# A change to a kernel

A Trainium2 kernel in raw Bass. Each change is traced through the code before it is run; then its result is given, and at the end why.

## The inputs

From the reference program:

~~~python
D_MODEL = 1024
BATCH = 1
SEQ = 256
DEPTH = 2
N_A_LAYERS = DEPTH // 2
N_B_LAYERS = DEPTH - N_A_LAYERS
D_FF = 2816
RWKV_HEAD = 64
RWKV_HEADS = D_MODEL // RWKV_HEAD
LORA_DECAY = 64
LORA_AAA = 64
LORA_GATE = 160
RWKV_LN_EPS = 64e-5
N_SHIFT_MIX = 6
DIFF_HEAD = 64
DIFF_HEADS = D_MODEL // (2 * DIFF_HEAD)
DIFF_V_HEAD = 2 * DIFF_HEAD
Q_BLOCK = 128
NORM_EPS = 1e-6
SUBLN_EPS = 1e-5
DEPTH_2 = 1
CHUNK = 64
HEAD_DIM = 64
RMS_EPS = 1e-6
NEG_INF = -1e30
SWA_Q_HEADS = 8
SWA_KV_HEADS = 2
SWA_GROUP = SWA_Q_HEADS // SWA_KV_HEADS
SWA_WINDOW = 128
SWA_WINDOW_CHUNKS = SWA_WINDOW // CHUNK
SWA_KEYS = (SWA_WINDOW_CHUNKS + 1) * CHUNK
SWA_WIDTH = SWA_Q_HEADS * HEAD_DIM
SWA_KV_WIDTH = SWA_KV_HEADS * HEAD_DIM
SB_HEADS = 8
SB_WIDTH = SB_HEADS * HEAD_DIM
SB_BLOCK = 128
N_BRANCHES = 2
IN_WIDTH = SWA_WIDTH + 2 * SWA_KV_WIDTH + 3 * SB_WIDTH + N_BRANCHES * D_MODEL
PEER_HEADS = 8
PEER_N_KEYS = 128
PEER_N_EXPERTS = PEER_N_KEYS * PEER_N_KEYS
PEER_QUERY_DIM = 256
def setup_inputs(seed=0):
    out = dict(first_inputs(seed))
    for name, value in second_inputs(seed + 1).items():
        if name != "x":
            out[name + "_2"] = value
    return out
def setup_inputs(seed=0):
    import zlib
    import numpy as np
    out = dict(_drawn_inputs(seed))
    spreads = {}
    factors = {'mix_norm': 2.719,
     'rwkv_w1': 4.083,
     'rwkv_w2': 4.118,
     'rwkv_a0': 2.799,
     'rwkv_k_k': 5.094,
     'rwkv_k_a': 4.238,
     'rwkv_ln_g': 4.64,
     'rwkv_ln_b': 3.757,
     'kv_norm': 3.61,
     'k_norm': 4.727,
     'diff_q_norm': 4.956,
     'diff_subln': 5.141,
     'mix_norm_gain_2': 3.862,
     'gate_bias_2': 2.985,
     'swa_q_gain_2': 8.0,
     'swa_k_gain_2': 8.0,
     'swa_sinks_2': 6.143,
     'ffn_norm_gain_2': 15.98}
    for name, (base, spread) in spreads.items():
        noise = np.random.default_rng([zlib.crc32(name.encode()), seed]).standard_normal(out[name].shape)
        drawn = base * np.exp(spread * noise) if base else spread * noise
        out[name] = jnp.asarray(drawn.astype(out[name].dtype))
    for name, factor in factors.items():
        out[name] = (out[name] * factor).astype(out[name].dtype)
    return out
~~~

## The kernel

This version passes the check below. Parts that the changes do not touch are left out, as marked.

~~~python
import math
from contextlib import ExitStack
import numpy as np
import concourse.bass as bass
import concourse.mybir as mybir
from concourse.alu_op_type import AluOpType as ALU
F32 = mybir.dt.float32
F32R = mybir.dt.float32r
U32 = mybir.dt.uint32
BF16 = mybir.dt.bfloat16
ACT = mybir.ActivationFunctionType
AX = mybir.AxisListType
P = 128
T = 256
TB = T // P
D = 1024
KC = D // P
FF = 2816
FC = FF // P
UNIT = 2048
TILE = 1024
RAW_SLOTS = 4
SLOTS = 3
BANK = 512
HEADS = 16
HD = 64
DH = 8
KEYS = 128
# ... lines 29 to 39 left out
FFN_TILES = 3 * FC
# ... lines 41 to 45 left out
    out, at = {}, 0
# ... lines 47 to 50 left out
FIRST, N_TILES = offsets(STAGES)
# ... lines 52 to 67 left out
    def mark(self, *keys, by=1):
        self.count += by
        for key in keys:
            self.values[key] = self.count
        return self.semaphore, by
    def at(self, key):
        return self.semaphore, self.values[key] if key in self.values else self.first_time()
# ... lines 75 to 87 left out
def across(ap, n):
    return ap.unsqueeze(1).to_broadcast([P, n, ap.shape[1]])
def by_head(ap, width=HD):
    return ap.rearrange("p (h i) -> p h i", i=width)
def col(k, name, n=0, size=KC):
    a = COL_AT[name][0] + n * size
    return k.cols[:, a:a + size]
# ... lines 95 to 108 left out
def load_tile(k, n):
    sync, slot = k.sync, n % RAW_SLOTS
    if n >= RAW_SLOTS:
        last = n - RAW_SLOTS
        sync.wait_ge(*(k.tile_used.at(last) if unsplit(last) else low_made(k, last)))
# ... lines 114 to 116 left out
def split_high(k, upto):
    scalar = k.scalar
    while k.high_at < min(upto, N_TILES):
        n = k.high_at
        if unsplit(n):
            k.high_at += 1
            continue
        scalar.wait_ge(*k.landed[n % RAW_SLOTS].at(n))
        if n >= SLOTS:
            scalar.wait_ge(*k.tile_used.at(n - SLOTS))
        scalar.activation(k.high[:, n % SLOTS, :], k.raw[:, n % RAW_SLOTS, :], ACT.Copy).then_inc(
            *k.tile_high_made.mark(n))
        k.high_at += 1
def split_low(k, upto):
    vector = k.vector
    while k.low_at < min(upto, N_TILES):
        n = k.low_at
        if not on_pool(n) and not unsplit(n):
            vector.wait_ge(*k.tile_high_made.at(n))
            vector.tensor_tensor(k.low[:, n % SLOTS, :], k.raw[:, n % RAW_SLOTS, :],
                                 k.high[:, n % SLOTS, :].bitcast(F32), ALU.subtract).then_inc(*k.tile_low_made.mark(n))
        k.low_at += 1
# ... lines 139 to 147 left out
def take(k):
    n = k.taken
    k.taken += 1
    k.tensor.wait_ge(*low_made(k, n))
    return n, (k.high[:, n % SLOTS, :], k.low[:, n % SLOTS, :])
# ... lines 153 to 157 left out
def bank(k, name, emptied, key):
    b = k.bank_order[k.bank_turn % len(k.bank_order)]
    k.bank_turn += 1
    if k.bank_emptied[b]:
        before, at = k.bank_emptied[b]
        k.tensor.wait_ge(*before.at(at))
# ... lines 164 to 169 stand in the diff
    return k.psum[:, k.bank_of.get(name, 0), :]
def products(k, out, still, moving, first, last):
    k.tensor.matmul(out, still[0], moving[0], start=first, stop=False)
    k.tensor.matmul(out, still[0], moving[1], start=False, stop=False)
    return k.tensor.matmul(out, still[1], moving[0], start=False, stop=last)
def part(pair, *index):
    return (pair[0][index], pair[1][index])
EVERY = slice(None)
def block(tb):
    return slice(tb * P, (tb + 1) * P)
def half_of(n):
    return slice(n * BANK, (n + 1) * BANK)
def feature_major(k, ps, src, ready=None, passed=None):
    n, pair = take(k)
    pair = tuple(t.rearrange("p (k n) -> p k n", k=KC) for t in pair)
# ... lines 185 to 187 left out
        ins = products(k, ps, part(pair, EVERY, c, EVERY), part(src, EVERY, c, EVERY), c == 0, c == KC - 1)
        if passed:
            passed(c, ins)
    ins.then_inc(*k.tile_used.mark(n))
    return n
def feature_major_side_by_side(k, ps, both, ready=None):
# ... lines 194 to 200 left out
        ins = k.tensor.matmul(ps, high[:, c, :], both[:, c, :, :], start=(c == 0), stop=(c == KC - 1),
                              skip_group_check=True)
        if c == 0:
            k.tensor.matmul(ps[:, 0:T], low[:, c, :], both[:, c, 0, :], start=False, stop=False, skip_group_check=True)
    ins.then_inc(*k.tile_used.mark(n))
def tensor_features(k, stage, src, ready=None):
    first, end = FIRST[stage]
    for g in range((end - first) // 2):
        ps = bank(k, (stage, g), k.features_out, (stage, g))
# ... lines 210 to 212 left out
def tensor_tokens(k, stage, src, out, ready=None, chunks=KC, first=0, width=BANK, after={}):
    at, end = FIRST[stage]
    rows = TILE // width
    for g in range((end - at) * rows // chunks):
        ps = [bank(k, (stage, tb, g), out, (stage, tb, g)) for tb in range(TB)]
        for c0 in range(0, chunks, rows):
            n, pair = take(k)
            pair = tuple(t.rearrange("p (k n) -> p k n", k=rows) for t in pair)
            for tb in range(TB):
                for c in range(rows):
                    if ready:
                        ready(tb, first + c0 + c)
                    ins = products(k, ps[tb][:, 0:width], part(src, EVERY, first + c0 + c, block(tb)),
                                   part(pair, EVERY, c, EVERY), c0 + c == 0, c0 + c == chunks - 1)
                if tb == 0 and c0 + rows == chunks:
                    ins.then_inc(*k.bank_summed.mark((stage, tb, g)))
            ins.then_inc(*k.tile_used.mark(n))
        ready = None
        if g in after:
            after[g]()
def turn(k, ps, src, n=4):
    for c in range(n):
        ins = k.tensor.transpose(ps[:, c * P:(c + 1) * P], src[:, c * P:(c + 1) * P], k.ident)
# ... lines 236 to 239 left out
    after = NORMS[s]
    return k.x_loaded[tb].at("x") if after is None else k.x_updated.at((after, tb, half))
def scalar_norm(k, s, xn, whole, ahead, parts=True):
    scalar = k.scalar
    for tb in range(TB):
# ... lines 245 to 252 left out
    scalar.activation(xn[:, 1, :], k.x[:, 1, :], ACT.Copy, scale=k.small[:, 1:2]).then_inc(
        *k.scaled_by_scalar.mark((s, 1)))
    for tb in range(TB if parts else 0):
# ... lines 256 to 259 left out
def vector_norm(k, s, xn, whole, gain, ahead, parts=True):
    vector = k.vector
    for tb in range(TB):
# ... lines 263 to 271 left out
    def low(tb, half):
        chunks = slice(4 * half, 4 * half + 4)
        vector.wait_ge(*k.h_high_made.at((s, tb, half)))
        vector.tensor_tensor(k.hT[1][:, chunks, block(tb)], whole[:, chunks, block(tb)],
                             k.hT[0][:, chunks, block(tb)].bitcast(F32), ALU.subtract).then_inc(
                                 *k.h_low_made.mark((s, tb, half)))
    for i, (tb, half) in enumerate(pieces):
# ... lines 279 to 289 left out
    for tb in range(TB):
# ... lines 291 to 295 left out
    for tb in range(TB):
# ... lines 297 to 314 left out
def tensor_x(k, s):
    waits = [bool(e) and e[0] is k.x_updated and e[1][2] == 1 for e in k.bank_emptied]
    use_banks(k, sorted((4, 5, 6, 7, 0, 1, 2, 3), key=lambda b: waits[b]))
    for c in range(KC):
        ps = bank(k, ("x", s, c), k.h_low_made, (s, c))
        for tb in range(TB):
# ... lines 321 to 324 left out
def scalar_x(k, s, ahead, to=None):
    scalar, to = k.scalar, to or k.hT
    def squares(half):
        for tb in range(TB if s != "ffn10" else 0):
# ... lines 329 to 334 left out
    for c in range(KC):
        scalar.wait_ge(*k.x_turned.at((s, c)))
        scalar.activation(to[0][:, c, :], result(k, ("x", s, c))[:, 0:T], ACT.Copy, scale=gain_of(k, s, c)).then_inc(
# ... lines 338 to 347 left out
    for tb in range(TB if s != "ffn10" else 0):
# ... lines 349 to 356 left out
    for tb in range(TB):
        k.pool.wait_ge(*k.mean_made.at((s, tb)))
        k.pool.tensor_tensor(root(k, tb), root(k, tb), k.minus_half[:, 0:1], ALU.pow).then_inc(*k.root_made.mark((s, tb)))
def vector_diagonal(k, s, diagonal):
    for tb in range(TB):
        k.vector.wait_ge(*root_known(k, s, tb))
        k.vector.tensor_scalar(half_root(k, tb), root(k, tb), 0.5, None, ALU.mult)
        k.vector.tensor_scalar(diagonal[:, block(tb)], k.ident, root(k, tb), None, ALU.mult).then_inc(
            *k.root_spread.mark((s, "diagonal")))
def tensor_spread_root(k, s, ones, diagonal):
    ps = bank(k, (s, "root"), k.low_sum_out, (s, "root"))
# ... lines 368 to 372 left out
def x_by_feature(k, s):
    return lambda c: k.tensor.wait_ge(*k.h_low_made.at((s, c)))
def x_by_token(k, s):
    return lambda tb, c: tb or k.tensor.wait_ge(*k.h_low_made.at((s, c)))
def h_by_token(k, s):
    def ready(tb, c):
        if c % 4 == 0:
            k.tensor.wait_ge(*k.h_low_made.at((s, tb, c // 4)))
    return ready
def vector_add(k, stage, tile):
    vector = k.vector
    for g in range(2):
        split_low(k, tile(g) + SLOTS)
        for tb in range(TB):
            vector.wait_ge(*(k.tile_used.at(tile(g)) if tb else k.bank_summed.at((stage, tb, g))))
            xs = k.x[:, tb, half_of(g)]
            vector.tensor_tensor(xs, result(k, (stage, tb, g)), xs, ALU.add).then_inc(
                *k.x_updated.mark((stage, tb, g), (NAMED_AFTER[stage], tb, g)))
# ... lines 391 to 397 left out
        n, pair = take(k)
# ... lines 399 to 403 left out
        for tb, half in ((0, 0), (1, 0), (0, 1), (1, 1)):
# ... lines 405 to 418 left out
    for tb in range(TB):
# ... lines 420 to 449 left out
def vector_ffn(k, s):
# ... lines 451 to 477 left out
    last = base + FFN_TILES - 1
    split_low(k, last + SLOTS - 1)
    for tb, half in ((0, 0), (1, 0), (0, 1), (1, 1)):
# ... lines 481 to 484 left out
def rwkv_rooms(k):
# ... lines 486 to 489 left out
    r.update(
# ... lines 491 to 496 left out
        sums=late[:, 0, :], centred=late[:, 1, :], p_in=u(0), p_inv=u(14),
# ... lines 498 to 524 left out
def four(g, tb=0):
# ... lines 526 to 549 left out
def tensor_rwkv(k):
# ... lines 551 to 558 left out
        ps = bank(k, name, k.lora_hidden, name)
# ... lines 560 to 565 left out
    pair = (("lora_w", 3, slice(0, 64)), ("lora_a", 4, slice(64, P)))
    ps = [bank(k, name, k.lora_hidden, name) for name, _, _ in pair]
# ... lines 568 to 570 left out
        for i, (name, n, rows) in enumerate(pair):
# ... lines 572 to 578 left out
        ps = [bank(k, (name, c), k.lora_out, (name, c)) for name, _, _ in pair]
# ... lines 580 to 584 left out
    ps = bank(k, "norms", k.key_norm, "largest")
# ... lines 586 to 588 left out
        ins = tensor.matmul(ps[0:HEADS, 0:T], r["sel"][:, c, :], r["square"][:, c * T:(c + 1) * T], start=(c == 0),
                            stop=(c == KC - 1))
# ... lines 591 to 596 left out
    for tb in range(TB):
# ... lines 598 to 605 left out
        ps = bank(k, ("spread", c), k.key_normed, c)
# ... lines 607 to 611 left out
        ps = bank(k, ("w_r", g), k.scaled, ("r", g))
# ... lines 613 to 621 left out
    for g in range(2):
        if g:
            tensor_bonus(k)
        ps = [bank(k, ("w_v", tb, g), k.v_out, ("w_v", tb, g)) for tb in range(TB)]
        for c0 in range(0, KC, 2):
# ... lines 627 to 630 left out
            for tb in range(TB):
                for c in range(2):
                    still, last = values[:, c0 + c, block(tb)], c0 + c == KC - 1
# ... lines 634 to 644 left out
    ps = bank(k, "bonus", k.scaled, "bonus")
    tensor.wait_ge(*k.rk_made.at("rk"))
    tensor.wait_ge(*k.key_norm.at("bonus_sel"))
    for tb in range(TB):
# ... lines 649 to 655 left out
        for i, c0 in enumerate((0, 4)):
# ... lines 657 to 660 left out
def tensor_w_o(k):
    tensor, first = k.tensor, FIRST["w_o"][0]
# ... lines 663 to 670 left out
    for g in range(2):
        ps = [bank(k, ("w_o", tb, g), k.x_updated, ("w_o", tb, g)) for tb in range(TB)]
        for c0 in range(0, KC, 2):
            if (g, c0) not in early:
                n, pair = take(k)
                early[g, c0] = n, tuple(t.rearrange("p (k n) -> p k n", k=2) for t in pair)
                last = pass_tile(ps[0], early[g, c0][1], 0, c0)
# ... lines 678 to 690 left out
    ps = bank(k, ("turned y", tb, half), k.y_low_made, (tb, half))
# ... lines 692 to 696 left out
        ps = [bank(k, (kind, tb, 2 * gg + h), taken_out, (kind, tb, 2 * gg + h)) for h in range(2)]
# ... lines 698 to 709 left out
    for tb in range(TB):
        ps = [bank(k, ("X5", tb, beta), out[tb], ("X5", tb, beta)) for beta in range(2)]
# ... lines 712 to 719 left out
    for tb in range(TB):
        ps = [bank(k, ("TIT5", tb, beta), out[tb], ("TIT5", tb, beta)) for beta in range(2)]
# ... lines 722 to 742 left out
        ps = bank(k, ("X6", 0, half), out[0], ("X6", 0, half))
# ... lines 744 to 749 left out
        ps = bank(k, ("X6", 1, half), out[1], ("X6", 1, half)), bank(k, ("TIT6", 0, half), out[0], ("TIT6", 0, half))
# ... lines 751 to 758 left out
        ps = bank(k, ("TIT6", 1, half), out[1], ("TIT6", 1, half))
# ... lines 760 to 797 left out
    def add(ps, half, term, first=False, last=False):
# ... lines 799 to 808 left out
        ps = per_head("w", tb, half)
# ... lines 810 to 822 left out
        ps = per_head("y", tb, half)
# ... lines 824 to 833 left out
        ps = bank(k, "state", k.state_made, "S0")
# ... lines 835 to 900 left out
    more = [None, (3, 0), (3, 1), (4, 0), (4, 1), (5, 0), (5, 1), None]
# ... lines 902 to 919 left out
        ins = vector.tensor_tensor_scan(r["sums"][:, cols], r["keep"], r["sig"][:, cols], 0.0, ALU.mult, ALU.add)
    ins.then_inc(*k.decays.mark("sums"))
    vector.wait_ge(*k.decays.at("sums"))
    vector.tensor_copy(mid, blk(r["sums"])[:, :, P // 2 - 1])
    vector.tensor_copy(end, blk(r["sums"])[:, :, P - 1]).then_inc(*k.decays.mark("ends"))
# ... lines 925 to 951 left out
    vector.scalar_tensor_tensor(out=a_s[:, :, 0], in0=a_s[:, :, 0], scalar=-1.0, in1=r["first"], op0=ALU.mult, op1=ALU.mult)
# ... lines 953 to 957 left out
        cols, ps = half_of(g), result(k, ("w_r", g))
# ... lines 959 to 989 left out
        step = r["scratch"][:, 0:below * so_far].rearrange("p (i c) -> p i c", c=so_far)
# ... lines 991 to 1029 left out
    S0, ps = r["S0"], result(k, "state")
# ... lines 1031 to 1129 left out
def scalar_rwkv(k):
# ... lines 1131 to 1142 left out
    def evac_k(g):
        split_high(k, first_k + 2 * g + 1 + SLOTS)
        scalar.wait_ge(*k.tile_used.at(first_k + 2 * g + 1))
        ps = result(k, ("w_k", g))
        scalar.activation(r["kT"][:, 2 * g:2 * g + 2, :], ps.rearrange("p (c t) -> p c t", t=T), ACT.Copy)
        for i in range(2):
            c = 2 * g + i
            ins = scalar.activation(r["kk"][:, c, :], ps[:, i * T:(i + 1) * T], ACT.Identity,
                                    scale=col(k, "k_k")[:, c:c + 1])
# ... lines 1152 to 1181 left out
    for c in range(KC):
        ins = scalar.activation(r["rate"][:, c * T:(c + 1) * T], r["aT"][:, c, :], ACT.Identity,
                                scale=col(k, "k_a")[:, c:c + 1], bias=r["one_less_k_a"][:, c:c + 1])
# ... lines 1185 to 1189 left out
    for tb in range(TB):
# ... lines 1191 to 1197 left out
    scalar.activation(r["carry_scale"], r["carry_scale"], ACT.Exp, scale=-DECAY).then_inc(*k.decayed.mark("carry"))
    split_high(k, first_r + 4 + SLOTS)
    scalar.wait_ge(*k.scaled.at("k'"))
    for tb in range(TB):
# ... lines 1202 to 1206 left out
    for quarter in range(QUARTERS):
        if quarter == 2:
            split_high(k, first_r + 5 + SLOTS)
        rows = rows_of(quarter)
        ins = scalar.activation(r["diagonal"][rows, :, :], r["MT"][rows, :, rows], ACT.Copy)
    ins.then_inc(*k.mt_made.mark("diagonal"))
    for g in range(2):
        scalar.wait_ge(*k.tile_used.at(first_v + 4 * g + 3))
        for tb in range(TB):
            scalar.activation(r["v_tok"][:, tb, half_of(g)], result(k, ("w_v", tb, g)), ACT.Copy).then_inc(
                *k.v_out.mark(("w_v", tb, g)))
        if g == 0:
            scalar.wait_ge(*k.small_turned.at("TI"))
            for quarter in range(2):
                rows = rows_of(quarter)
# ... lines 1222 to 1277 left out
def pool_rwkv(k):
# ... lines 1279 to 1281 left out
    pool.wait_ge(*k.decays.at("sums"))
# ... lines 1283 to 1294 left out
    for quarter in (2, 3, 0, 1):
        rows = rows_of(quarter)
        pool.tensor_copy(r["TIT"][rows, :, rows], r["turned"][rows, :, :].rearrange("p i q -> p q i")).then_inc(
            *k.small_copied.mark("TIT"))
        pool.wait_ge(*k.small_copied.now())
    for tb in range(TB):
        pool_factors(k, tb)
    for tb in range(TB):
# ... lines 1303 to 1337 left out
def kv_rooms(k):
    r = k.room["kv"]
    scratch, shared = r["scratch"], r["shared"]
    r.update(whole=fm(scratch[:, 0, :]), xn=tm(scratch[:, 1, :]), k_tok=tm(scratch[:, 2, :]), square=scratch[:, 0, 0:BANK],
             kT=fm(shared[:, 0, :]), v_tok=tm(shared[:, 1, :]))
# ... lines 1343 to 1345 left out
def tensor_kv(k):
    r = k.room["kv"]
    tensor_x(k, "kv")
    def turn_keys(g):
        for tb in range(TB):
            ps = bank(k, ("keys", tb, g), k.keys_made, (tb, g))
            k.tensor.wait_ge(*k.keys_normed.at((tb, g)))
            turn(k, ps, r["piece"](tb, g)).then_inc(*k.keys_turned.mark((tb, g)))
    tensor_tokens(k, "w_kv", k.hT, k.kv_out, x_by_token(k, "kv"), after={2: lambda: turn_keys(0), 3: lambda: turn_keys(1)})
def scalar_kv(k):
    scalar, r, first = k.scalar, k.room["kv"], FIRST["w_kv"][0]
    scalar_x(k, "kv", first + SLOTS)
    for g in range(4):
        last = first + 4 * g + 3
        split_high(k, last + SLOTS)
        scalar.wait_ge(*k.tile_used.at(last))
        for tb in range(TB):
            dst = (r["k_tok"] if g < 2 else r["v_tok"])[:, tb, half_of(g % 2)]
            scalar.wait_ge(*root_known(k, "kv", tb))
            scalar.activation(dst, result(k, ("w_kv", tb, g)), ACT.Copy, scale=root(k, tb)).then_inc(
                *k.kv_out.mark(("w_kv", tb, g)))
def vector_kv(k):
    vector, r, first = k.vector, k.room["kv"], FIRST["w_kv"][0]
    vector_x(k, "kv", first + SLOTS)
    def sums(g):
        for tb in range(TB):
            vector.wait_ge(*k.kv_out.at(("w_kv", tb, g)))
            vector_square_sum(k, r["piece"](tb, g), 8, 1e-6, r["square"], r["ss"](tb, g), k.keys_summed, (tb, g))
    def scale(g):
        for tb in range(TB):
            vector_scale_heads(k, r["piece"](tb, g), r["ss"](tb, g), k.keys_root, (tb, g), k.keys_normed)
    def take_out(g):
        for tb in range(TB):
            vector.wait_ge(*k.keys_turned.at((tb, g)))
            vector.tensor_scalar(r["kT"][:, 4 * g:4 * g + 4, block(tb)],
                                 result(k, ("keys", tb, g)).rearrange("p (c t) -> p c t", t=P), col(k, "k_norm", 0, 1), 1.0,
                                 ALU.mult, ALU.mult).then_inc(*k.keys_made.mark((tb, g)))
    vector.wait_ge(*k.h_low_made.now())
# ... lines 1384 to 1393 left out
    split_low(k, first + 15 + SLOTS - 1)
# ... lines 1395 to 1399 left out
        for tb in range(TB):
            pool_root(k, r["ss"](tb, g), 8, k.keys_summed, (tb, g), k.keys_root)
def diff_rooms(k):
    r = k.room["diff"]
    u = lambda i: r["arena"][:, i, :]
    r.update(whole=fm(u(0)), xn=tm(u(1)), q_tok=tm(u(1)), o_tok=tm(u(1)), square=u(2)[:, 0:BANK], qT=fm(u(4)),
             turned=lambda n: u(9)[:, (n % 4) * BANK:(n % 4) * BANK + BANK], work=lambda n: u(5 + n % 4), lam=u(3)[:, 0:4 * HD],
             pairs=u(3)[:, BANK:BANK + 2 * HD], sums=k.small[:, 16:18], neg_lam=k.small[:, 18:19],
             subln=k.small[:, 19:20], stat=lambda n: k.small[:, 128 + 8 * (n % 4):136 + 8 * (n % 4)])
    r["piece"] = lambda tb, g: r["q_tok"][:, tb, half_of(g)]
    r["ss"] = lambda tb, g: k.small[:, 64 + 16 * tb + 8 * g:72 + 16 * tb + 8 * g]
    r["out_square"] = lambda tb: u(2)[:, half_of(tb)]
# ... lines 1412 to 1417 stand in the diff
def sync_diff(k):
    sync, r, A = k.sync, k.room["diff"], k.A
    sync.wait_ge(*k.tile_used.at(FIRST["ffn10"][1] - 1))
    a = CONST_AT["causal_dist"][0]
    sync.dma_start(r["dist"][:, :], A["consts"][:, a:a + 3 * P]).then_inc(*k.loaded["dist"].mark("dist", by=16))
    lam = A["lam"]
    sync.dma_start(r["lam"], bass.AP(lam.tensor, lam.offset, [[0, P], [1, lam.shape[1]]])).then_inc(
        *k.loaded["lam"].mark("lam", by=16))
def tensor_diff(k):
# ... lines 1427 to 1448 stand in the diff
        weights = r["work"](n)[:, 2 * T:2 * T + (qb + 1) * P]
        ps = bank(k, ("turned", n), k.turned_out, n)
        tensor.wait_ge(*k.weights_made.at(n))
        turn(k, ps, weights, qb + 1).then_inc(*k.weights_turned.mark(n))
    def values(n):
        h, qb = DIFF_UNITS[n]
        ps = bank(k, ("values", n), k.attended, n)
        tensor.wait_ge(*k.turned_out.at(n))
        for c in range(qb + 1):
            ins = tensor.matmul(ps[:, 0:P], r["turned"](n)[:, c * P:(c + 1) * P], shared["v_tok"][:, c, h * P:(h + 1) * P],
                                start=(c == 0), stop=(c == qb))
        ins.then_inc(*k.values_done.mark(n))
    def turn_out(half):
        for tb in range(TB):
# ... lines 1463 to 1497 stand in the diff
        for m in range(2):
            ins = scalar.activation(s[:, m, :], s[:, m, :], ACT.Exp, bias=st[:, m:m + 1], accum_out=st[:, 2 + m:3 + m])
        ins.then_inc(*k.softened.mark(n))
    def turned(n):
        h, qb = DIFF_UNITS[n]
        scalar.wait_ge(*k.weights_turned.at(n))
        scalar.activation(r["turned"](n)[:, 0:(qb + 1) * P], result(k, ("turned", n))[:, 0:(qb + 1) * P], ACT.Copy).then_inc(
            *k.turned_out.mark(n))
    def take_out(n):
        h, qb = DIFF_UNITS[n]
        scalar.wait_ge(*k.values_done.at(n))
        scalar.activation(r["o_tok"][:, qb, h * P:(h + 1) * P], result(k, ("values", n))[:, 0:P], ACT.Copy).then_inc(
            *k.attended.mark(n))
    def out_high(half):
        for tb in range(TB):
# ... lines 1513 to 1519 stand in the diff
        if 0 <= step - 4 < units:
# ... lines 1521 to 1531 stand in the diff
    lam, done = r["lam"].rearrange("p (a b i) -> p a b i", a=2, b=2), k.lam_steps
    pairs = r["pairs"].rearrange("p (a i) -> p a i", a=2)
    vector.wait_ge(*k.loaded["lam"].at("lam"))
    vector.tensor_tensor(pairs, lam[:, :, 0, :], lam[:, :, 1, :], ALU.mult).then_inc(*done.mark())
    vector.wait_ge(*done.now())
    vector.tensor_reduce(r["sums"], pairs, AX.X, ALU.add).then_inc(*done.mark("sums"))
    vector.tensor_scalar(r["subln"], col(k, "subln", 0, 1), 1.0 - LAM_INIT, None, ALU.mult).then_inc(*done.mark("subln"))
    def sums(g):
        for tb in range(TB):
            vector.wait_ge(*k.q_out.at(("diff_w_q", tb, g)))
            vector_square_sum(k, r["piece"](tb, g), 8, 1e-6, r["square"], r["ss"](tb, g), k.keys_summed, ("q", tb, g))
# ... lines 1543 to 1567 stand in the diff
        keys, slope = (qb + 1) * P, 2.0 ** (-8.0 * (h + 1) / DH)
        s, st = diff_scores(k, n), r["stat"](n)
        vector.wait_ge(*k.scores_done.at(n))
        if n >= 4:
            vector.wait_ge(*k.weights_turned.at(n - 4))
        for m in range(2):
            vector.scalar_tensor_tensor(out=s[:, m, :], in0=r["dist"][:, qb * P:qb * P + keys], scalar=slope,
                                        in1=result(k, ("scores", n, m))[:, 0:keys], op0=ALU.mult, op1=ALU.add).then_inc(
                                            *k.scores_out.mark((n, m)))
        vector.wait_ge(*k.scores_out.now())
        vector.tensor_reduce(st[:, 0:2], s, AX.X, ALU.max, negate=True).then_inc(*k.scores_out.mark((n, "top")))
    def weigh(n):
        h, qb = DIFF_UNITS[n]
        s, st, made = diff_scores(k, n), r["stat"](n), k.weights_made
        vector.wait_ge(*k.softened.at(n))
        vector.reciprocal(st[:, 4:6], st[:, 2:4]).then_inc(*made.mark())
# ... lines 1584 to 1586 left out
        vector.scalar_tensor_tensor(out=r["work"](n)[:, 2 * T:2 * T + (qb + 1) * P], in0=s[:, 0, :], scalar=st[:, 4:5],
                                    in1=s[:, 1, :], op0=ALU.mult, op1=ALU.add).then_inc(*made.mark(n))
    def out_norm(half):
        for tb in range(TB):
            vector.wait_ge(*k.attended.at(8 * half + 7))
            vector_square_sum(k, r["o_tok"][:, tb, half_of(half)], 4, 1e-5, r["out_square"](tb), r["out_ss"](tb, half),
                              k.out_summed, (tb, half), width=P)
    def out_scale(half):
        for tb in range(TB):
            vector_scale_heads(k, r["o_tok"][:, tb, half_of(half)], r["out_ss"](tb, half), k.out_root, (tb, half),
                               k.out_normed, width=P)
    def out_low(half):
        chunks = slice(4 * half, 4 * half + 4)
        for tb in range(TB):
            vector.wait_ge(*k.out_high_made.at((tb, half)))
            vector.scalar_tensor_tensor(out=k.hT[1][:, chunks, block(tb)],
# ... lines 1603 to 1624 stand in the diff
    for g in range(2):
        for tb in range(TB):
            pool_root(k, r["ss"](tb, g), 8, k.keys_summed, ("q", tb, g), k.keys_root)
    for half in range(2):
        for tb in range(TB):
# ... lines 1630 to 1634 left out
    r.update(window=m[:, 0:3 * P], before=m[:, 3 * P:6 * P], before_neg=m[:, 6 * P:9 * P], bias=u(0), sinks=k.small[:, 16:24],
             ones=u(9)[:, 0:P], diagonal=u(9)[:, P:P + T], root=u(9)[:, P + T:P + 2 * T], q_a=tm(u(1))[:, :, 0:BANK],
             kv_a=u(2)[:, 0:2 * T].rearrange("p (b c) -> p b c", b=TB),
             k_dup=u(2)[:, 2 * T:4 * T].rearrange("p (b g d i) -> p b g d i", b=TB, g=2, d=2),
             qbT=fm(u(3))[:, 0:4, :], kbT=fm(u(3))[:, 4:8, :], v_b=u(4)[:, 0:D].rearrange("p (b c) -> p b c", b=TB),
             gates=[u(5), u(6)], qaT=fm(u(7))[:, 0:4, :], kaT=fm(u(7))[:, 4:6, :], square=u(8)[:, 0:BANK],
# ... lines 1641 to 1647 left out
STICKS_AHEAD = 3
def mix2_units():
    sticks = [(c, qb, True) for c in range(4) for qb in range(TB)]
    windows = [(c, qb, False) for c in range(4) for qb in range(TB)]
    units = sticks[:STICKS_AHEAD]
# ... lines 1653 to 1659 left out
def mix2_area(k, n, area=0):
    keys = (MIX2_UNITS[n][1] + 1) * P
    return k.room["mix2"]["work"](n)[:, area * 2 * T:area * 2 * T + 2 * keys].rearrange("p (h k) -> p h k", h=2)
def sync_mix2(k):
    sync, r, A = k.sync, k.room["mix2"], k.A
    sync.wait_ge(*k.tile_used.at(FIRST["ffn11"][1] - 1))
# ... lines 1666 to 1671 left out
def tensor_mix2(k):
# ... lines 1673 to 1677 left out
    first = FIRST["in_qk_b"][0]
    for g in range(4):
        ps = bank(k, ("in_qk_b", g), k.features_out if g < 2 else k.ka_made, ("in_qk_b", g))
# ... lines 1681 to 1693 left out
        before, key = k.bank_emptied[b]
# ... lines 1695 to 1701 left out
    def scores(n):
        c, qb, stick = MIX2_UNITS[n]
        keys = (qb + 1) * P
        qT, kT, chunk = (r["qbT"], r["kbT"], c) if stick else (r["qaT"], r["kaT"], c // 2)
        ps = [bank(k, ("scores2", n, h), k.scores_out, (2, n, h)) for h in range(2)]
        for h in range(2):
            rows = slice(h * HD, (h + 1) * HD)
            ins = tensor.matmul(ps[h][:, 0:keys], qT[rows, c, block(qb)], kT[rows, chunk, 0:keys], start=True, stop=True)
        ins.then_inc(*k.scores_done.mark((2, n)))
    def turn_weights(n):
        c, qb, stick = MIX2_UNITS[n]
        area = r["work"](n)[:, 4 * T:6 * T] if stick else r["work"](n)[:, 0:2 * T]
        tensor.wait_ge(*(k.stick_made.at(n) if stick else k.softened.at((2, n))))
        ps = bank(k, ("turned2", n), k.turned_out if stick else k.window_turned_out, (2, n))
        turn(k, ps, area, 2 * (qb + 1)).then_inc(*k.weights_turned.mark((2, n)))
    def values(n):
        c, qb, stick = MIX2_UNITS[n]
        blocks = qb + 1
        v = r["v_b"] if stick else r["kv_a"]
        ps = bank(k, ("values2", n), k.attended, (2, n))
# ... lines 1722 to 1730 left out
    def gate(i):
        g, c0 = i // 4, 2 * (i % 4)
# ... lines 1733 to 1740 left out
        ins.then_inc(*k.tile_used.mark(n))
    units = len(MIX2_UNITS)
    last_stick, last_window = (max(n for n in range(units) if MIX2_UNITS[n][2] == stick) for stick in (True, False))
    def turn_y(name, last):
        for tb in range(TB):
            ps = bank(k, (name, tb), k.y2_low_made, (name, tb))
            tensor.wait_ge(*k.attended.at((2, last)))
# ... lines 1748 to 1782 left out
def scalar_mix2(k):
# ... lines 1784 to 1786 left out
    def copied(stage, dst, width=BANK):
        last = FIRST[stage][1] - 1
        split_high(k, last + SLOTS)
        scalar.wait_ge(*k.tile_used.at(last))
        for tb in range(TB):
            scalar.wait_ge(*root_known(k, "mix2", tb))
            scalar.activation(dst[:, tb, :], result(k, (stage, tb, 0))[:, 0:width], ACT.Copy, scale=root(k, tb)).then_inc(
# ... lines 1794 to 1798 left out
    for g in range(2):
        split_high(k, first + 2 * g + 1 + SLOTS)
        scalar.wait_ge(*k.tile_used.at(first + 2 * g + 1))
        src = result(k, ("in_qk_b", g)).rearrange("p (c t) -> p c t", t=T)
        scalar.activation(r["qbT"][:, 2 * g:2 * g + 2, :], src, ACT.Copy, scale=HD ** -0.5).then_inc(
            *k.features_out.mark(("in_qk_b", g)))
    copied("in_v_b", r["v_b"])
    def soften_window(n):
        s, st = mix2_area(k, n), r["stat"](n)
        scalar.wait_ge(*k.scores_out.at((2, n, "top")))
# ... lines 1809 to 1812 left out
    def soften_stick(n):
        z, e, done = mix2_area(k, n, 0), mix2_area(k, n, 1), k.stick_logs
        scalar.wait_ge(*k.scores_out.at((2, n, 1)))
        scalar.activation(e, z, ACT.Abs).then_inc(*done.mark())
        scalar.wait_ge(*done.now())
        scalar.activation(e, e, ACT.Exp, scale=-1.0).then_inc(*done.mark())
        scalar.wait_ge(*done.now())
        scalar.activation(e, e, ACT.Ln, bias=1.0).then_inc(*done.mark(n))
    def weigh_stick(n):
        pre, lb = mix2_area(k, n, 1), mix2_area(k, n, 2)
        keys = (MIX2_UNITS[n][1] + 1) * P
# ... lines 1824 to 1827 left out
    def turned(n):
        keys = 2 * (MIX2_UNITS[n][1] + 1) * P
        scalar.wait_ge(*k.weights_turned.at((2, n)))
        scalar.activation(r["turned"](n)[:, 0:keys], result(k, ("turned2", n))[:, 0:keys], ACT.Copy).then_inc(
            *k.turned_out.mark((2, n)))
    def take_out(n):
        c, qb, stick = MIX2_UNITS[n]
# ... lines 1835 to 1840 left out
        for h in range(2):
            ins = scalar.activation(to[:, h * HD:(h + 1) * HD], ps[:, h * HD:(h + 1) * HD], ACT.Copy,
                                    scale=r["stat"](n)[:, 4 + h:5 + h])
# ... lines 1844 to 1855 left out
    units = len(MIX2_UNITS)
# ... lines 1857 to 1892 left out
def vector_mix2(k):
# ... lines 1894 to 1936 left out
    def scored_window(n):
        c, qb, stick = MIX2_UNITS[n]
        keys = (qb + 1) * P
# ... lines 1940 to 1944 left out
        for h in range(2):
            slope = 2.0 ** (-8.0 * (2 * c + h + 1) / 8)
# ... lines 1947 to 1962 left out
    def copy_stick(n):
# ... lines 1964 to 1967 left out
        qb = MIX2_UNITS[n][1]
# ... lines 1969 to 1972 left out
    def weigh_stick(n):
        c, qb, stick = MIX2_UNITS[n]
# ... lines 1975 to 1986 left out
    def turned(n):
        keys = 2 * (MIX2_UNITS[n][1] + 1) * P
# ... lines 1989 to 2005 left out
    units = len(MIX2_UNITS)
# ... lines 2007 to 2029 left out
    for name, i in (("up_sb", 0), ("up_swa", 1)):
        for g in range(2):
            last = FIRST[name][0] + 2 * g + 1
# ... lines 2033 to 2066 left out
def peer_rooms(k):
# ... lines 2068 to 2070 left out
    r.update(unit=unit, whole=fm(unit(2)), ones=unit(3)[:, 0:P], diagonal=unit(3)[:, P:P + T], root=unit(3)[:, P + T:P + 2 * T],
             keys=unit(7).rearrange("p (s k) -> p s k", k=KEYS),
             qT=active[:, 8 * 8:8 * 10, :], score=[unit(12 + tb).rearrange("p (s k) -> p s k", k=KEYS) for tb in range(TB)],
# ... lines 2074 to 2118 left out
def tensor_peer(k):
# ... lines 2120 to 2126 left out
    def scores(h):
# ... lines 2128 to 2537 left out
def rooms(k, nc):
# ... lines 2539 to 2553 left out
    shared = room("kv", shared=([P, 2, UNIT], F32))
# ... lines 2555 to 2741 left out
def token_tiles(w, width=BANK):
    k, n = w.shape
    rows = TILE // width
    return w.reshape(k // (rows * P), rows, P, n // width, width).transpose(3, 0, 2, 1, 4).reshape(-1, P, TILE)
# ... lines 2746 to 2769 left out
def kernel(**inputs):
# ... lines 2771 to 2773 left out
    arrays = {"x": a["x"].reshape(TB, P, D)}
    cat = lambda *v: np.concatenate(v, axis=1)
    arrays["cols"] = cat(
# ... lines 2777 to 2780 left out
    arrays["consts"] = constants()
    arrays["ffn_in"] = a["ffn_w_in"].reshape(2, 2, KC, P, 2, FC, P).transpose(0, 1, 5, 4, 3, 2, 6).reshape(
        2, 2, FC, 2, P, TILE)
    arrays["ffn_out"] = a["ffn_w_out"].reshape(2, 2, FC, P, D)
    rows = lambda w: w.reshape(KC, P, -1).transpose(1, 0, 2)
    arrays["lora_in"] = np.concatenate([rows(a["rwkv_w1"][0]), rows(a["rwkv_a1"][0])], axis=2).reshape(P, KC * P)
    arrays["g1"] = rows(a["rwkv_g1"][0]).reshape(P, KC * 160)
    arrays["lora_out"] = cat(a["rwkv_w2"][0], a["rwkv_a2"][0])
    arrays["g2"] = a["rwkv_g2"][0]
    w_rkv = a["rwkv_w_rkv"][0]
    arrays["w_r"], arrays["w_k"], arrays["w_v"] = feature_tiles(w_rkv[0]), feature_tiles(w_rkv[1]), token_tiles(w_rkv[2])
    arrays["w_o"] = token_tiles(a["rwkv_w_o"][0])
# ... lines 2793 to 2799 stand in the diff
    arrays["in_kv_a"] = token_tiles(w[:, 512:768], 256)
    arrays["in_qk_b"] = feature_tiles(w[:, 768:1792])
    arrays["in_v_b"] = token_tiles(w[:, 1792:2304])
    arrays["in_gates"] = token_tiles(w[:, 2304:])
    arrays["gate_bias"] = a["gate_bias_2"]
    arrays["sinks"] = a["swa_sinks_2"]
    arrays["up_swa"], arrays["up_sb"] = token_tiles(a["w_up_swa_2"][0]), token_tiles(a["w_up_sb_2"][0])
    arrays["w_out"] = token_tiles(a["w_out_2"][0])
    arrays["peer_q"] = feature_tiles(a["peer_w_q_2"][0])
    arrays["sub_keys"] = a["peer_sub_keys_2"][0].reshape(16, P, P).transpose(2, 0, 1).reshape(P, 16 * P)
    u = a["peer_u_2"][0].reshape(KEYS, KEYS, KC, P)
    arrays["peer_u"] = u.transpose(1, 3, 2, 0).reshape(KEYS, P, TILE)
    arrays["peer_v"] = a["peer_v_2"][0].reshape(KEYS, KEYS, D).transpose(1, 0, 2)
    launch = {f"{name}_dram": np.ascontiguousarray(value) for name, value in arrays.items()}
# ... lines 2814 to 2825 left out
~~~

## The check

Each version is built for the chip and then run in the instruction-level simulator with its race detector on. The run must end, and the outputs must be finite and agree with the reference within bounds. A version can fail by a data race, a semaphore race, a deadlock, NaN or inf, wrong values, a read of memory that it has not written, or a refusal by the build. The simulator fills memory that was never written with NaN and refuses most reads of bytes that still belong to an earlier tile.

## Change 1, to the kernel above

~~~diff
--- before.py
+++ after.py
@@ -164,6 +164,9 @@
     k.bank_emptied[b] = (emptied, key)
     k.bank_of[name] = b
     return k.psum[:, b, :]
+def banks_in_turn(k):
+    at = k.bank_turn % len(k.bank_order)
+    return k.bank_order[at:] + k.bank_order[:at]
 def use_banks(k, banks):
     k.bank_order, k.bank_turn = list(banks), 0
 def result(k, name):
@@ -1412,6 +1415,7 @@
     r["out_ss"] = lambda tb, half: k.small[:, 32 + 8 * tb + 4 * half:36 + 8 * tb + 4 * half]
     return r
 DIFF_UNITS = [(h, qb) for h in range(DH) for qb in range(TB)]
+OUT_STEPS = (16, 17)
 def diff_scores(k, n):
     h, qb = DIFF_UNITS[n]
     return k.room["diff"]["work"](n)[:, 0:2 * T].rearrange("p (m k) -> p m k", m=2)[:, :, 0:(qb + 1) * P]
@@ -1427,22 +1431,39 @@
     tensor, r = k.tensor, k.room["diff"]
     shared = k.room["kv"]
     tensor_x(k, "diff")
-    tensor_tokens(k, "diff_w_q", k.hT, k.q_out, x_by_token(k, "diff"))
-    for g in range(2):
+    first_q = FIRST["diff_w_q"][0]
+    def query_tile(i, ps):
+        g, c0 = i // 4, 2 * (i % 4)
+        n, pair = take(k)
+        pair = tuple(t.rearrange("p (k n) -> p k n", k=2) for t in pair)
+        for tb in range(TB):
+            for c in range(c0, c0 + 2):
+                if tb == 0 and g == 0:
+                    tensor.wait_ge(*k.h_low_made.at(("diff", c)))
+                ins = products(k, ps[tb], part(k.hT, EVERY, c, block(tb)), part(pair, EVERY, c - c0, EVERY), c == 0,
+                               c == KC - 1)
+            if tb == 0 and c0 + 2 == KC:
+                ins.then_inc(*k.bank_summed.mark(("diff_w_q", tb, g)))
+        ins.then_inc(*k.tile_used.mark(n))
+    def query_banks(g):
+        return [bank(k, ("diff_w_q", tb, g), k.q_out, ("diff_w_q", tb, g)) for tb in range(TB)]
+    def turn_queries(g):
         for tb in range(TB):
             ps = bank(k, ("queries", tb, g), k.keys_made, ("q", tb, g))
             tensor.wait_ge(*k.keys_normed.at(("q", tb, g)))
             turn(k, ps, r["piece"](tb, g)).then_inc(*k.keys_turned.mark(("q", tb, g)))
-    tensor.wait_ge(*k.keys_made.at(("q", 1, 1)))
-    tensor.wait_ge(*k.keys_made.at((1, 1)))
     def scores(n):
         h, qb = DIFF_UNITS[n]
         keys = (qb + 1) * P
         ps = [bank(k, ("scores", n, m), k.scores_out, (n, m)) for m in range(2)]
+        if n == 0:
+            tensor.wait_ge(*k.keys_made.at((1, 1)))
+        if h % 4 == 0 and qb == 0:
+            tensor.wait_ge(*k.keys_made.at(("q", 1, h // 4)))
         for m in range(2):
             rows = slice(m * HD, (m + 1) * HD)
-            ins = tensor.matmul(ps[m][:, 0:keys], r["qT"][rows, h, block(qb)], shared["kT"][rows, h, 0:keys], start=True,
-                                stop=True)
+            ins = tensor.matmul(ps[m][:, 0:keys], r["qT"][rows, h, block(qb)], shared["kT"][rows, h, 0:keys],
+                                start=True, stop=True)
         ins.then_inc(*k.scores_done.mark(n))
     def turn_weights(n):
         h, qb = DIFF_UNITS[n]
@@ -1463,35 +1484,74 @@
             ps = bank(k, ("out", tb, half), k.out_low_made, (tb, half))
             tensor.wait_ge(*k.out_normed.at((tb, half)))
             turn(k, ps, r["o_tok"][:, tb, half_of(half)]).then_inc(*k.out_turned.mark((tb, half)))
+    def out_tile(i, ps):
+        g, c0 = i // 2 % 2, 4 * (i // 4) + 2 * (i % 2)
+        n, pair = take(k)
+        pair = tuple(t.rearrange("p (k n) -> p k n", k=2) for t in pair)
+        for tb in range(TB):
+            if c0 % 4 == 0:
+                tensor.wait_ge(*k.out_low_made.at((tb, c0 // 4)))
+            for c in range(2):
+                ins = products(k, ps[g][tb], part(k.hT, EVERY, c0 + c, block(tb)), part(pair, EVERY, c, EVERY), c0 + c == 0,
+                               c0 + c == KC - 1)
+            if tb == 0 and c0 + 2 == KC:
+                ins.then_inc(*k.bank_summed.mark(("diff_w_o", tb, g)))
+        ins.then_inc(*k.tile_used.mark(n))
+    ps = query_banks(0)
+    for i in range(4):
+        query_tile(i, ps)
+    ps = query_banks(1)
+    own = banks_in_turn(k)[-2:]
+    use_banks(k, banks_in_turn(k)[:-2])
+    query_tile(4, ps)
+    query_tile(5, ps)
+    turn_queries(0)
+    query_tile(6, ps)
     units = len(DIFF_UNITS)
-    for step in range(units + 5):
+    for step in range(units + 4):
         if 0 <= step - 4 < units:
             values(step - 4)
         if 0 <= step - 3 < units:
             turn_weights(step - 3)
         if step < units:
             scores(step)
+        if step == 1:
+            query_tile(7, ps)
+        if step == 3:
+            use_banks(k, banks_in_turn(k) + own)
+        if step == 5:
+            turn_queries(1)
         if step == units - 1:
             turn_out(0)
+            free = banks_in_turn(k)
+            use_banks(k, free[0:4])
+            sums = [[bank(k, ("diff_w_o", tb, g), k.x_updated, ("diff_w_o", tb, g)) for tb in range(TB)] for g in range(2)]
+            use_banks(k, free[4:])
+        if step in OUT_STEPS:
+            out_tile(OUT_STEPS.index(step), sums)
+    for i in range(len(OUT_STEPS), 4):
+        out_tile(i, sums)
     turn_out(1)
-    def out_ready(tb, c):
-        if c % 4 == 0:
-            tensor.wait_ge(*k.out_low_made.at((tb, c // 4)))
-    tensor_tokens(k, "diff_w_o", k.hT, k.x_updated, out_ready)
+    for i in range(4, 8):
+        out_tile(i, sums)
+    use_banks(k, range(8))
 def scalar_diff(k):
     scalar, r, first = k.scalar, k.room["diff"], FIRST["diff_w_q"][0]
     scalar_x(k, "diff", first + SLOTS)
-    for g in range(2):
-        last = first + 4 * g + 3
-        split_high(k, last + SLOTS)
-        scalar.wait_ge(*k.tile_used.at(last))
-        for tb in range(TB):
+    def copy_queries(g):
+        for tb in range(TB):
+            if tb == 0:
+                scalar.wait_ge(*k.bank_summed.at(("diff_w_q", tb, g)))
+            else:
+                scalar.wait_ge(*k.tile_used.at(first + 4 * g + 3))
             scalar.wait_ge(*root_known(k, "diff", tb))
             scalar.activation(r["piece"](tb, g), result(k, ("diff_w_q", tb, g)), ACT.Copy, scale=root(k, tb)).then_inc(
                 *k.q_out.mark(("diff_w_q", tb, g)))
+    split_high(k, first + 3 + SLOTS)
+    copy_queries(0)
+    split_high(k, first + 5 + SLOTS)
     scalar.wait_ge(*k.lam_steps.at("sums"))
     scalar.activation(r["sums"], r["sums"], ACT.Exp).then_inc(*k.lam_exp.mark("exp"))
-    split_high(k, FIRST["diff_w_o"][0] + SLOTS)
     def soften(n):
         s, st = diff_scores(k, n), r["stat"](n)
         scalar.wait_ge(*k.scores_out.at((n, "top")))
@@ -1513,7 +1573,7 @@
             scalar.wait_ge(*k.out_turned.at((tb, half)))
             scalar.activation(k.hT[0][:, 4 * half:4 * half + 4, block(tb)], result(k, ("out", tb, half)).rearrange(
                 "p (c t) -> p c t", t=P), ACT.Copy, scale=r["subln"]).then_inc(*k.out_high_made.mark((tb, half)))
-    units = len(DIFF_UNITS)
+    units, out = len(DIFF_UNITS), FIRST["diff_w_o"][0]
     for step in range(units + 5):
         if 0 <= step - 5 < units:
             take_out(step - 5)
@@ -1521,11 +1581,20 @@
             turned(step - 4)
         if 0 <= step - 2 < units:
             soften(step - 2)
-        if step == units:
+        if step == 1:
+            split_high(k, out)
+            split_high(k, out + 2)
+        if step == 2:
+            copy_queries(1)
+            split_high(k, out + 3)
+        if step == units - 1:
             out_high(0)
+        if step in OUT_STEPS:
+            split_high(k, out + SLOTS + 1 + OUT_STEPS.index(step))
+    split_high(k, out + 4 + SLOTS)
     out_high(1)
-    for g in range(2):
-        split_high(k, FIRST["diff_w_o"][0] + 4 * g + 3 + SLOTS)
+    for last in (5, 7):
+        split_high(k, out + last + SLOTS)
 def vector_diff(k):
     vector, r, first = k.vector, k.room["diff"], FIRST["diff_w_q"][0]
     vector_x(k, "diff", first + SLOTS)
@@ -1543,25 +1612,23 @@
     def scale(g):
         for tb in range(TB):
             vector_scale_heads(k, r["piece"](tb, g), r["ss"](tb, g), k.keys_root, ("q", tb, g), k.keys_normed)
+    def take_queries(g):
+        for tb in range(TB):
+            vector.wait_ge(*k.keys_turned.at(("q", tb, g)))
+            vector.tensor_scalar(r["qT"][:, 4 * g:4 * g + 4, block(tb)],
+                                 result(k, ("queries", tb, g)).rearrange("p (c t) -> p c t", t=P), col(k, "q_norm", 0, 1),
+                                 HD ** -0.5, ALU.mult, ALU.mult).then_inc(*k.keys_made.mark(("q", tb, g)))
     split_low(k, first + 3 + SLOTS)
     sums(0)
     split_low(k, first + 4 + SLOTS)
     scale(0)
-    split_low(k, first + 7 + SLOTS)
-    sums(1)
-    scale(1)
-    for g in range(2):
-        for tb in range(TB):
-            vector.wait_ge(*k.keys_turned.at(("q", tb, g)))
-            vector.tensor_scalar(r["qT"][:, 4 * g:4 * g + 4, block(tb)],
-                                 result(k, ("queries", tb, g)).rearrange("p (c t) -> p c t", t=P), col(k, "q_norm", 0, 1),
-                                 HD ** -0.5, ALU.mult, ALU.mult).then_inc(*k.keys_made.mark(("q", tb, g)))
+    split_low(k, first + 5 + SLOTS)
     vector.wait_ge(*k.lam_exp.at("exp"))
     vector.tensor_tensor(r["neg_lam"], r["sums"][:, 1:2], r["sums"][:, 0:1], ALU.subtract).then_inc(*done.mark())
     vector.wait_ge(*done.now())
     vector.tensor_scalar(r["neg_lam"], r["neg_lam"], LAM_INIT, None, ALU.subtract).then_inc(*done.mark("lam"))
     vector.wait_ge(*done.now())
-    split_low(k, FIRST["diff_w_o"][0] + SLOTS)
+    take_queries(0)
     vector.wait_ge(*k.loaded["dist"].at("dist"))
     def scored(n):
         h, qb = DIFF_UNITS[n]
@@ -1603,22 +1670,35 @@
                                         in0=result(k, ("out", tb, half)).rearrange("p (c t) -> p c t", t=P),
                                         scalar=r["subln"], in1=k.hT[0][:, chunks, block(tb)].bitcast(F32), op0=ALU.mult,
                                         op1=ALU.subtract).then_inc(*k.out_low_made.mark((tb, half)))
-    units = len(DIFF_UNITS)
+    units, out = len(DIFF_UNITS), FIRST["diff_w_o"][0]
     for step in range(units + 5):
         if 0 <= step - 3 < units:
             weigh(step - 3)
         if 0 <= step - 1 < units:
             scored(step - 1)
+        if step in (1, 2):
+            split_low(k, out + step)
+        if step == 3:
+            sums(1)
+        if step == 4:
+            scale(1)
+        if step == 5:
+            split_low(k, out + 3)
+        if step == 6:
+            take_queries(1)
+        if step == units - 3:
+            out_norm(0)
         if step == units - 2:
-            out_norm(0)
-        if step == units - 1:
             out_scale(0)
-        if step == units + 2:
+        if step == units:
             out_low(0)
+        if step - 1 in OUT_STEPS:
+            split_low(k, out + SLOTS + 1 + OUT_STEPS.index(step - 1))
     out_norm(1)
     out_scale(1)
+    split_low(k, out + 4 + SLOTS - 1)
     out_low(1)
-    vector_add(k, "diff_w_o", lambda g: FIRST["diff_w_o"][0] + 4 * g + 3)
+    vector_add(k, "diff_w_o", lambda g: out + (5, 7)[g])
 def pool_diff(k):
     r = k.room["diff"]
     pool_x(k, "diff")
@@ -2793,7 +2873,7 @@
     arrays["ln"] = cat(a["rwkv_ln_g"], a["rwkv_ln_b"])
     arrays["w_kv"] = token_tiles(a["w_kv"])
     arrays["diff_w_q"] = token_tiles(a["diff_w_q"][0])
-    arrays["diff_w_o"] = token_tiles(a["diff_w_o"][0])
+    arrays["diff_w_o"] = token_tiles(a["diff_w_o"][0])[[0, 1, 4, 5, 2, 3, 6, 7]]
     arrays["lam"] = a["diff_lambda"].reshape(1, 4 * HD)
     w = a["w_in_2"][0]
     arrays["in_q_a"] = token_tiles(w[:, 0:512])
~~~

### Trace

1. The hunks in diff order.
 - `banks_in_turn`: the bank order rotated to the next turn.
 - `OUT_STEPS = (16, 17)`.
 - `tensor_diff`: query and out tiles are placed by hand among the attention steps; two or four PSUM banks leave the rotation; `keys_made` waits move into `scores`.
 - `scalar_diff`: `copy_queries(g)` with `bank_summed`, `split_high` moved, `out_high(0)` at step 15.
 - `vector_diff`: `take_queries(g)`, second sums/scale at steps 3 and 4, out norm at 13/14/16, new `split_low` points, and `vector_add` on tiles out+5 and out+7.
 - Host: `diff_w_o` tiles permuted.

2. Does the permutation agree with `out_tile`? `token_tiles` is column-group major: tile 4g+j holds chunks 2j, 2j+1. After `[0,1,4,5,2,3,6,7]`, positions 0..7 hold (g,c0) = (0,0),(0,2),(1,0),(1,2),(0,4),(0,6),(1,4),(1,6). `g = i // 2 % 2`, `c0 = 4 * (i // 4) + 2 * (i % 2)` gives that list. start falls at c=0 (i=0,2), stop at c=7 (i=5,7), matching `(5, 7)[g]` in `vector_add`. The indices match.

3. Early banks. `tensor_x` sets the order with turn 0 and takes eight; call them B0..B7. The printed part shows no other take. Queries g=0 get B0,B1; g=1 get B2,B3. `banks_in_turn` is B4..B7,B0..B3, so `own` = B2,B3 and six rotate. `turn_queries(0)`: B4,B5. Step 0 scores: B6,B7. Step 1: B0,B1, waiting for `q_out` of g=0, which scalar gives before its loop. Tile 7 then finishes in B2,B3, untouched meanwhile. The open accumulation is safe: by the Trainium skill (PSUM), a first matmul clears the bits of its own bank only.

4. Step 2 scores: B4,B5, waiting for `take_queries(0)`, before vector's loop. Step 3: turned(0) in B6, scores(3) in B7,B0. The order becomes B1,B4,B5,B6,B7,B0,B2,B3. Step 4: B1,B4,B5,B6; B6 waits for `turned_out(0)`, scalar step 4. Step 5: B7,B0,B2,B3; B2,B3 wait for `q_out` g=1, scalar step 2. `turn_queries(1)`: B1 waits attended(0), B4 turned_out(1), both scalar step 5. Step 7 scores reuse B1,B4 after `keys_made` of vector step 6, which needs only the step 5 turns.

5. Is there a cycle around query g=1? Scalar step 2 runs soften(0), then waits for tile first+7. Tensor reaches that after scores(1). Tile 7's high waits `tile_used` of first+4 and its low is in `split_low(k, first + 5 + SLOTS)`, before vector's loop. Vector step 3 `sums(1)` waits scalar step 2; step 4 `scale(1)` waits Pool, whose g=1 roots wait for those sums. Tensor waits `keys_normed` at step 5. No loop.

6. Are early weight tiles reachable? Scalar step 1 makes highs of out, out+1, waiting for `tile_used` of first+5 and first+6, already issued before step 0 on tensor. Step 2 makes out+2 after tile first+7. Vector lows: out at step 1, out+1 at step 2, out+2 at step 5. Each low follows `tile_high_made`, whose scalar wait also frees the low slot. Raw slots follow `low_made(n-4)`.

7. Did moving the `dist` wait before out's lows create a sync stall? The order of `load_tile` and `sync_diff` is left out. Vector already waits for `lam`, issued later in the same `sync_diff`, before `split_low(k, first + 3 + SLOTS)`. That older wait is stricter.

8. Overlaid memory: `q_tok` and `o_tok` are both u(1). take_out(0) writes half 0 after values_done(0), later on tensor than `turn_queries(0)`. Half 1 is first written by take_out(8) at scalar step 13, after `turn_queries(1)` at step 5. The square areas in u(2) are used by vector work alone. `qT` chunks 4..7 are written at vector step 6 and first read by scores(8), after `keys_made.at(("q", 1, 1))`; step 0 has ("q",1,0) and (1,1).

9. Steps 14 and 15. Even steps take B5,B6,B7,B0; odd steps B2,B3,B1,B4. Step 15 ends with turn_out(0) in B5,B6, waiting attended(10) and turned_out(11), scalar step 15 before `out_high(0)`. `free` is B7,B0,B2,B3,B1,B4,B5,B6. The sums get B7,B0,B2,B3, waiting for scores_out(14), attended(11) and turned_out(12). The last two are scalar step 16, reached after `out_high(0)`, whose `out_turned` was issued before these bank waits. It closes.

10. Step 16: values(12) in B1, turn 13 in B4, both after scored(15), vector step 16, which precedes `out_low(0)`. out_tile(0) waits `out_low_made`; scalar's high of out+3 waits out_tile(0), after its turned(12) and soften(14). Step 17: B5,B6 after out_low(0); weights_made(14) needs softened(14), already past. The high of out+4 waits out_tile(1). Vector's low of out+3 at step 17 follows weigh(14). Steps 18 and 19 use B1,B4 and B5, needing scalar steps 17 and 18. `range(units + 4)` ends at 19, where values(15) runs, so none is dropped.

11. Tail: tiles 2 and 3 have lows. turn_out(1) takes B6,B1. Scalar makes out+5, out+6 after uses of out+2, out+3, before `out_high(1)`. Vector makes low out+5, then out_low(1). Out+7 waits out+4, used after out_low(1); vector asks for it only in `vector_add`. The final bounds out+8 and out+10 agree on scalar and vector.

12. hT reuse: `out_high(0)` overwrites chunks 0..3 after `out_turned`, later on tensor than query tile 7. `out_high(1)` writes chunks 4..7, which tiles 0..3 do not read. `copy_queries` and `vector_add` read bank tb=0 after its last matmul's `bank_summed`, while tensor writes the other bank, so no collision.

13. The riskiest new access is the accumulation held across attention in B7,B0,B2,B3. `use_banks(k, free[4:])` keeps rotation out, and the emptied waits close with scalar step 16. No fault was followed to an end; the forecast is that the version passes, with the left-out helpers as remaining risk.

Verdict before the run: it passes the check (chance of passing: 88 in 100).

### Result

The version passed the check. It also gave the right result on a Trainium2 chip.

## Why change 1 passed

A near version failed with a data race:

~~~text
PsumBankConflict: PSUM bank conflict (core 0): PE WRITE(psum) and the earlier PE WRITE(psum) both use PSUM bank 1, partitions 0-31, and nothing orders them: the earlier instruction is PE instruction #4508 and engine PE is only synchronized with PE instructions through #4495. PSUM collision: two Tensor Engine matmuls from different row tiles (stationary operands at SBUF partitions 0 and 64, tiling mode 64x128) write the same PSUM bank quadrant (partitions 0-127 and 0-127) without ordering. The PE array runs different row tiles of one tiling mode concurrently; on trn2 this is NRT error 1004 (PSUM_COLLISION) at 4 or more fp32 columns per matmul and silently wrong sums at 1-2 columns.
[cut]
~~~

From that version to this one (the hunks that bear on the fault; 3 others are left out):

~~~diff
--- before.py
+++ after.py
@@ -1456,5 +1456,5 @@
         h, qb = DIFF_UNITS[n]
         keys = (qb + 1) * P
-        ps = bank(k, ("scores", n), k.scores_out, n)
+        ps = [bank(k, ("scores", n, m), k.scores_out, (n, m)) for m in range(2)]
         if n == 0:
             tensor.wait_ge(*k.keys_made.at((1, 1)))
@@ -1463,5 +1463,5 @@
         for m in range(2):
             rows = slice(m * HD, (m + 1) * HD)
-            ins = tensor.matmul(ps[:, m * T:m * T + keys], r["qT"][rows, h, block(qb)], shared["kT"][rows, h, 0:keys],
+            ins = tensor.matmul(ps[m][:, 0:keys], r["qT"][rows, h, block(qb)], shared["kT"][rows, h, 0:keys],
                                 start=True, stop=True)
         ins.then_inc(*k.scores_done.mark(n))
@@ -1636,7 +1638,8 @@
         if n >= 4:
             vector.wait_ge(*k.weights_turned.at(n - 4))
-        vector.scalar_tensor_tensor(out=s, in0=across(r["dist"][:, qb * P:qb * P + keys], 2), scalar=slope,
-                                    in1=result(k, ("scores", n)).rearrange("p (m t) -> p m t", m=2)[:, :, 0:keys],
-                                    op0=ALU.mult, op1=ALU.add).then_inc(*k.scores_out.mark(n))
+        for m in range(2):
+            vector.scalar_tensor_tensor(out=s[:, m, :], in0=r["dist"][:, qb * P:qb * P + keys], scalar=slope,
+                                        in1=result(k, ("scores", n, m))[:, 0:keys], op0=ALU.mult, op1=ALU.add).then_inc(
+                                            *k.scores_out.mark((n, m)))
         vector.wait_ge(*k.scores_out.now())
         vector.tensor_reduce(st[:, 0:2], s, AX.X, ALU.max, negate=True).then_inc(*k.scores_out.mark((n, "top")))
~~~

The place most easily broken is `scores(n)`. Its two matmuls contract 64 rows each: `rows = slice(m * HD, (m + 1) * HD)` puts the stationary operand `r["qT"][rows, h, block(qb)]` at partition 0 and then at 64. These are two row tiles of one tiling mode, with no wait between them. The deciding rule is in the Trainium skill's PSUM page and in the message: different row tiles of one tiling mode may not write one bank quadrant unordered, and queue order does not suffice.

This version holds because `ps = [bank(k, ("scores", n, m), k.scores_out, (n, m)) for m in range(2)]` gives each m its own bank, written as `ps[m][:, 0:keys]`. Reuse of either bank waits for its own `scores_out` mark.

The near version took one bank and wrote `ps[:, m * T:m * T + keys]`. The columns are disjoint, but the bank and quadrants are shared. The message matches: bank 1, stationary operands at 0 and 64, mode 64x128, PE synchronised only through #4495 while the earlier write is #4508. The pair is likely m=0 and m=1 of one unit; the message does not name the lines. The passing kernel before the change already used two banks here. The near version's chip run: not run.

The trace in hindsight. The forecast was right, but no step tested the row-tile rule. Steps 3, 4 and 9 traced separate banks for each pair of scores without asking why two are needed, and step 13 named a different risk, "the accumulation held across attention". 

Recounted: `own` is B2,B3; after step 3 the order starts at B1; even steps from 6 to 14 use B5,B6,B7,B0; the sums get B7,B0,B2,B3, last freed by scalar step 16; scalar step 17 makes the high of out+4.

Step 3's bank start rests partly on left-out lines of `tensor_x`; step 5's Pool root, step 7's load order and step 8's "vector work alone" rest on unprinted helpers or lines. The pass settles these doubts for the simulator; the correct chip result agrees.

To carry over. When a change reworks PSUM banks around matmuls that contract 64 rows at partitions 0 and 64, check that the two row tiles, if in one tiling mode, write different banks or quadrants or are ordered by a wait or an explicit drain; disjoint columns in one bank quadrant do not separate them.
